# A change to a kernel

A Trainium2 kernel in raw Bass for eight cores. Each change is traced through the code before it is run; then its result is given, and at the end why.

## The inputs

From the reference program:

~~~python
D_MODEL = 1024
BATCH = 8
SEQ = 2048
DEPTH = 1
MLA_HEADS = 8
Q_LORA_RANK = 384
KV_LORA_RANK = 128
QK_NOPE_DIM = 64
QK_ROPE_DIM = 32
V_HEAD_DIM = 64
QK_HEAD_DIM = QK_NOPE_DIM + QK_ROPE_DIM
MLA_WIDTH = MLA_HEADS * V_HEAD_DIM
Q_BLOCK = 128
ROPE_THETA = 10000.0
SGU_GROUPS = 8
SGU_GROUP_DIM = 64
SGU_WIDTH = SGU_GROUPS * SGU_GROUP_DIM
CHUNK = 128
RMS_EPS = 1e-6
LN_EPS = 1e-5
DN_ALPHA = (2.0 * DEPTH) ** 0.25
DN_BETA = (8.0 * DEPTH) ** -0.25
IN_SPLITS = (Q_LORA_RANK, KV_LORA_RANK, QK_ROPE_DIM, MLA_WIDTH,
             SGU_WIDTH, SGU_WIDTH, SGU_WIDTH, D_MODEL, D_MODEL)
IN_WIDTH = sum(IN_SPLITS)
def setup_inputs(seed: int = 0) -> dict:
    key = jax.random.key(seed)
    ks = jax.random.split(key, 17)
    nrm = jax.random.normal
    f32 = jnp.float32
    x = nrm(ks[0], (BATCH, SEQ, D_MODEL), f32)
    offset = jax.random.randint(ks[1], (BATCH, 1), 0, 4096, dtype=jnp.int32)
    positions = (offset + jnp.arange(SEQ, dtype=jnp.int32)[None, :]).astype(jnp.int32)
    w_in = nrm(ks[2], (DEPTH, D_MODEL, IN_WIDTH), f32) * D_MODEL ** -0.5
    b_in = 0.02 * nrm(ks[3], (DEPTH, IN_WIDTH), f32)
    g_q = 1.0 + 0.02 * nrm(ks[4], (DEPTH, Q_LORA_RANK), f32)
    w_uq = nrm(ks[5], (DEPTH, Q_LORA_RANK, MLA_HEADS, QK_HEAD_DIM), f32) * Q_LORA_RANK ** -0.5
    g_kv = 1.0 + 0.02 * nrm(ks[6], (DEPTH, KV_LORA_RANK), f32)
    w_ukv = nrm(ks[7], (DEPTH, KV_LORA_RANK, MLA_HEADS, QK_NOPE_DIM + V_HEAD_DIM), f32) * KV_LORA_RANK ** -0.5
    w_oa = nrm(ks[8], (DEPTH, MLA_WIDTH, D_MODEL), f32) * (MLA_WIDTH ** -0.5 * DN_BETA)
    sgu_ln_g = 1.0 + 0.02 * nrm(ks[9], (DEPTH, SGU_WIDTH), f32)
    sgu_ln_b = 0.02 * nrm(ks[10], (DEPTH, SGU_WIDTH), f32)
    w_s = nrm(ks[11], (DEPTH, SGU_GROUPS, CHUNK, CHUNK), f32) * CHUNK ** -0.5
    b_s = 1.0 + 0.02 * nrm(ks[12], (DEPTH, SGU_GROUPS, CHUNK), f32)
    w_ob = nrm(ks[13], (DEPTH, SGU_WIDTH, D_MODEL), f32) * (SGU_WIDTH ** -0.5 * DN_BETA)
    w_out = nrm(ks[14], (DEPTH, D_MODEL, D_MODEL), f32) * (D_MODEL ** -0.5 * DN_BETA)
    ln_g = 1.0 + 0.02 * nrm(ks[15], (DEPTH, D_MODEL), f32)
    ln_b = 0.02 * nrm(ks[16], (DEPTH, D_MODEL), f32)
    return {"x": x, "positions": positions, "w_in": w_in, "b_in": b_in,
            "g_q": g_q, "w_uq": w_uq, "g_kv": g_kv, "w_ukv": w_ukv, "w_oa": w_oa,
            "sgu_ln_g": sgu_ln_g, "sgu_ln_b": sgu_ln_b, "w_s": w_s, "b_s": b_s,
            "w_ob": w_ob, "w_out": w_out, "ln_g": ln_g, "ln_b": ln_b}
~~~

## The kernel

This version passes the check below. Parts that the changes do not touch are left out, as marked.

~~~python
import math
import numpy as np
import concourse.bass as bass
import concourse.mybir as mybir
from concourse.bass_utils import run_bass_kernel_spmd
from contextlib import ExitStack
F32 = mybir.dt.float32
BF16 = mybir.dt.bfloat16
I32 = mybir.dt.int32
AF = mybir.ActivationFunctionType
ALU = mybir.AluOpType
X = mybir.AxisListType.X
S_ = 2048
D_ = 1024
NT = 4
TC = 512
ALPHA = 2.0 ** 0.25
QSCALE = 96.0 ** -0.5
RMS_EPS = 1e-6
LN_EPS = 1e-5
PI = math.pi
C1 = 6.28125
# ... lines 23 to 31 stand in the diff
    def __init__(self, e):
        self.e = e
        self.at = {}
    def wait_ge(self, sem, value):
# ... lines 36 to 78 stand in the diff
    return plan
def build():
    nc = bass.Bass("TRN2", target_bir_lowering=False)
    def din(name, shape, dt=F32):
        return nc.dram_tensor(name, shape, dt, kind="ExternalInput").ap()
# ... lines 84 to 99 left out
    with ExitStack() as st:
        def sb(name, shape, dt):
            return st.enter_context(nc.sbuf_tensor(name, shape, dt))
        def sem(name):
            return st.enter_context(nc.semaphore(name))
# ... lines 105 to 111 stand in the diff
        wbf = sb("wbf", [128, NRING * 1024], BF16)
# ... lines 113 to 120 stand in the diff
        col = sb("col", [128, 304], F32)
# ... lines 122 to 129 stand in the diff
        qTf = qT[:, :, :].rearrange("p a b -> p (a b)")
        tmpf = tmp[:, :].bitcast(F32)
        early = [wst[0][:, :], wst[1][:, :]] + [t_[:, 4 * k:4 * k + 4, 1536:2048].bitcast(F32)
                                                for t_ in (kT, qT) for k in range(2)]
# ... lines 134 to 140 stand in the diff
        wkv = YB[:, 4608:5632]
        wq = YB[:, 5632:7936].rearrange("p (c n) -> p c n", c=3)
        wV = YB[:, 0:4096].rearrange("p (c n) -> p c n", c=8)
        bvb = YB[:, 4096:5120].bitcast(F32)
        ybT = YB[:, :].rearrange("p (c n) -> p c n", c=4)
        cqn = [tmp[:, i * 1536:(i + 1) * 1536].rearrange("p (c n) -> p c n", c=3) for i in range(2)]
        ckvn = [tmp[:, 3072 + i * 512:3584 + i * 512] for i in range(2)]
        ang = [tmpf[:, 2048 + i * 512:2560 + i * 512] for i in range(3)]
# ... lines 149 to 158 stand in the diff
        rp = [Rw[:, k, :] for k in range(4)]
        vn = ZA[:, 0:4096].bitcast(BF16).rearrange("k (t f) -> k t f", t=16)
        vt = [ZA[:, 4096 + i * 512:4608 + i * 512] for i in range(4)]
        za = ZA[:, :].rearrange("p (c n) -> p c n", c=4)
        tabK = wbf[64:128, 0:4096].bitcast(F32)
# ... lines 164 to 170 stand in the diff
        TA = [Vp[:, i * 2048:i * 2048 + 1024].bitcast(F32) for i in range(3)]
        TB = [Vp[:, i * 2048 + 1024:i * 2048 + 2048].bitcast(F32) for i in range(3)]
        lnG, lnB = Vp[:, 6144:8192].bitcast(F32), Vp[:, 8192:10240].bitcast(F32)
# ... lines 174 to 177 left out
        def ts(tc):
            return slice(tc * TC, (tc + 1) * TC)
        def ya(p, c):
            at = p * 2048 + c * 512
            return ZA[:, at:at + 256].bitcast(BF16)
# ... lines 183 to 209 stand in the diff
        def piece(src, n, dst, inner):
            pieces.append((src, n, dst, inner))
            return len(pieces)
# ... lines 213 to 225 left out
        NE = len(pieces)
        for k in range(4):
            v_in = piece(w_v[k], 1024, wV[:, 2 * k:2 * k + 2, :], 512)
        g_in = [0] * 36
        def group(i):
# ... lines 231 to 240 left out
        def stage(i):
            return i % NEARLY if i < NE else (i - NE) % 2
        def uses(i):
            return sum(1 for k in range(i + 1) if stage(k) == stage(i))
# ... lines 245 to 260 stand in the diff
                w.wait_ge(p_u if i % 2 else p_zb, 4 * (i // 2) + 4)
            elif i < 12:
                w.wait_ge(p_za, 4 * (i - 8) + 4)
# ... lines 264 to 273 stand in the diff
        def sync(e):
            w = Waits(e)
            def load(i):
                src, n, dst, inner = pieces[i]
                w.wait_ge(g_cast, before(i) + 1)
                if stage(i) >= 2:
                    e.dma_start(out=early[stage(i)][:, 0:n // 256, :],
                                in_=src.rearrange("p (a b) -> p a b", b=256)).then_inc(d_st[stage(i)], 16)
                else:
                    e.dma_start(out=early[stage(i)][:, 0:n], in_=src).then_inc(d_st[stage(i)], 16)
# ... lines 284 to 304 left out
            w.wait_ge(p_ex, 32)
            e.dma_start(out=bvb, in_=b_v.partition_broadcast(128)).then_inc(d_bv, 16)
# ... lines 307 to 315 stand in the diff
                e.dma_start(out=xrow[t % 4], in_=x[t * 128:(t + 1) * 128, :]).then_inc(d_x[t % 4], 16)
            for t in range(4):
                load_rows(t)
            for t in range(16):
# ... lines 320 to 322 left out
                if t < 15:
                    w.wait_ge(g_o, t + 1)
# ... lines 325 to 329 left out
        def pool(e):
            w = Waits(e)
            def cast(i):
# ... lines 333 to 339 left out
                else:
# ... lines 341 to 346 left out
                    e.tensor_copy(out=dst, in_=s_).then_inc(g_cast, 1)
            def cast_group(i):
                if i >= NRING:
                    group_done(w, i - NRING)
                cast(g_in[i] - 1)
            e.memset(onesb[:], 1.0).then_inc(g_const, 1)
            e.memset(onesf[:], 1.0).then_inc(g_const, 1)
            e.memset(nhalf[:], -0.5).then_inc(g_const, 1)
            e.memset(epsq[:], RMS_EPS).then_inc(g_const, 1)
            for i in range(kv_in + 4):
# ... lines 357 to 364 stand in the diff
                w.wait_ge(v_kpe, 2 * tc + 2)
                e.tensor_tensor(out=kpeb[:, ts(tc)], in0=kt1, in1=kt2, op=ALU.add).then_inc(g_kpe, 1)
            def query_rope(tc):
                w.wait_ge(d_rot, 32 * tc)
                w.wait_ge(v_qx, 4 * tc + 3)
                e.tensor_tensor(out=xr[0], in0=rp[0], in1=rp[1], op=ALU.subtract).then_inc(g_rot, 1)
                w.wait_ge(v_qx, 4 * tc + 4)
                e.tensor_tensor(out=xr[1], in0=rp[2], in1=rp[3], op=ALU.add).then_inc(g_rot, 1)
# ... lines 373 to 396 left out
            for t in range(16):
# ... lines 398 to 404 left out
                e.tensor_scalar(out=rs, in0=mv[:, 1:2], scalar1=LN_EPS, scalar2=None, op0=ALU.add).then_inc(g_rs, 1)
                w.wait_ge(g_rs, 2 * t + 1)
                e.tensor_tensor(out=rs, in0=rs, in1=nhalf[:, 0:1], op=ALU.pow).then_inc(g_rs, 1)
            for p in range(4):
                for tc in range(NT):
                    n = 4 * p + tc
                    w.wait_ge(a_zb, n + 1)
                    w.wait_ge(a_u, n + 1)
# ... lines 413 to 442 stand in the diff
                for r_ in range(2):
                    if 17 + 3 * m + r_ < 36:
                        cast_group(17 + 3 * m + r_)
# ... lines 446 to 465 left out
        def tensor(e):
# ... lines 467 to 601 left out
            for p in range(4):
                w.wait_ge(g_cast, g_in[8 + p])
                for tc in range(NT):
                    n = 4 * p + tc
                    w.wait_ge(a_za, n - 3)
                    project(ring(8 + p), tc, ps[:, n % 4, :]).then_inc(p_za, 1)
            w.wait_ge(v_mix, 16)
# ... lines 609 to 661 stand in the diff
                for tc in range(NT):
                    it = 4 * m + tc
                    b = 4 * (it % 2)
                    w.wait_ge(g_cast, g_in[12 + 3 * m])
                    w.wait_ge(a_m, 2 * (it - 2) + 1)
                    project(ring(12 + 3 * m), tc, ps[:, b, :]).then_inc(p_ga, 1)
                    w.wait_ge(g_cast, g_in[13 + 3 * m])
                    w.wait_ge(a_m, 2 * (it - 2) + 2)
# ... lines 670 to 676 stand in the diff
                    w.wait_ge(v_yb, 16)
                    w.wait_ge(v_m, 2 * (it - 2) + 2)
                    for p in range(4):
                        i = e.matmul(ps[:, b + 3, :], lhsT=wab[:, 4 + p, :], rhs=ybT[:, p, ts(tc)], start=p == 0, stop=p == 3)
                    i.then_inc(p_ab, 1)
            w.wait_ge(g_cast, o_in[7])
            w.wait_ge(a_m, 64)
            w.wait_ge(v_m, 64)
            for t in range(16):
                w.wait_ge(g_add, 28 + t // 4 + 1)
# ... lines 687 to 692 left out
                i.then_inc(p_o, 1)
        def scalar(e):
            w = Waits(e)
# ... lines 696 to 702 stand in the diff
            def spread_out(k):
                w.wait_ge(p_tab, k + 1)
                dst = (cosT, sinT, tabK)[k // 4][:, ts(k % 4)]
                first = 64 if k >= 8 else 0
                e.activation(out=dst, in_=ps[first:128, 4 + k % 4, :], func=AF.Copy, scale=1.0).then_inc(a_tab, 1)
            for tc in range(NT):
                for g in range(4):
                    n = 4 * tc + g
                    w.wait_ge(p_lat, n + 1)
                    w.wait_ge(v_cn, 4 * tc)
                    w.wait_ge(g_rot, 2 * (tc - 1))
                    e.activation(out=Rw[:, g, :], in_=ps[:, g, :], func=AF.Identity, bias=bm[:, g:g + 1],
                                 scale=1.0).then_inc(a_lat, 1)
                    w.wait_ge(p_sq, 4 * (tc - 1) + g + 1)
                    e.activation(out=SQ[:, g, :], in_=ps[:, g, :], func=AF.Square, bias=bm[:, g:g + 1],
                                 scale=1.0).then_inc(a_lat, 1)
# ... lines 719 to 721 left out
                for k in range(2):
                    w.wait_ge(p_sq, 4 * tc + 3 + k)
                    e.activation(out=SQ[:, k, :], in_=ps[:, 4 + k, :], func=AF.Ln, bias=epsq[:, 0:1],
                                 scale=(1.0 / 384, 1.0 / 128)[k]).then_inc(a_r, 1)
                for k in (1, 0):
                    w.wait_ge(a_r, 4 * tc + 2)
                    e.activation(out=SQ[:, k, :], in_=SQ[:, k, :], func=AF.Exp, scale=-0.5).then_inc(a_r, 1)
                def query_out(qc):
                    w.wait_ge(g_cast, NE if qc == 3 else 0)
                    for i, row in ((2, 0), (3, 0), (4, 0), (4, 1), (5, 0), (5, 1)):
                        w.wait_ge(p_q, 6 * qc + i + 1)
                        e.activation(out=qT[0:64, 2 * (i - 2) + row, ts(qc)],
                                     in_=ps[64 * row:64 * row + 64, QBANK[i], :], func=AF.Copy, scale=1.0).then_inc(a_qn, 1)
                if tc >= 1:
                    query_out(tc - 1)
                w.wait_ge(g_cast, NE if tc == 3 else 0)
# ... lines 738 to 750 stand in the diff
                    t = s_
                    w.wait_ge(v_v1, t + 1)
                    e.activation(out=vt[t % 4], in_=vt[t % 4], func=AF.Gelu_apprx_tanh).then_inc(a_v, 1)
                if s_ >= 3:
# ... lines 755 to 757 left out
                    e.activation(out=vn[:, t, :], in_=vt[t % 4], func=AF.Identity, bias=nmr, scale=rs).then_inc(a_nv, 1)
            for p in range(4):
                for tc in range(NT):
# ... lines 761 to 763 left out
                    e.activation(out=zb[tc], in_=ps[:, n % 3, :], func=AF.Silu, bias=bm[:, 12 + p:13 + p],
                                 scale=1.0).then_inc(a_zb, 1)
                for tc in range(NT):
                    n = 4 * p + tc
                    w.wait_ge(p_u, n + 1)
                    w.wait_ge(v_yb, n - 1)
                    e.activation(out=ub[n % 2], in_=ps[:, 3 + n % 3, :], func=AF.Gelu_apprx_tanh, bias=bm[:, 8 + p:9 + p],
                                 scale=1.0).then_inc(a_u, 1)
            for p in range(4):
                for tc in range(NT):
                    n = 4 * p + tc
                    w.wait_ge(p_za, n + 1)
# ... lines 776 to 803 stand in the diff
                w.wait_ge(g_add, it - 2)
                w.wait_ge(p_ga, it + 1)
                e.activation(out=TA[it % 3], in_=ps[:, b, :], func=AF.Tanh, bias=bmh[:, 16 + m:17 + m],
                             scale=0.5).then_inc(a_m, 1)
                w.wait_ge(p_gb, it + 1)
                e.activation(out=TB[it % 3], in_=ps[:, b + 1, :], func=AF.Tanh, bias=bmh[:, 24 + m:25 + m],
                             scale=0.5).then_inc(a_m, 1)
            for t in range(17):
                if t < 16:
# ... lines 813 to 815 left out
                    e.activation(out=junk, in_=rr[t % NR], func=AF.Square, bias=mean, scale=1.0,
                                 accum_out=ssq).then_inc(a_sq, 1)
                if t >= 1:
                    mean, ssq, rf, nmr, sm = rstat[(t - 1) % NR]
                    w.wait_ge(v_nmr, t)
                    w.wait_ge(g_rf, 2 * t)
                    w.wait_ge(a_sq, t)
                    e.activation(out=rr[(t - 1) % NR], in_=rr[(t - 1) % NR], func=AF.Identity, bias=nmr,
                                 scale=rf).then_inc(a_o, 1)
        def vector(e):
            w = Waits(e)
            n = 0
# ... lines 828 to 840 stand in the diff
                    n = step(e.tensor_scalar(out=A0, in0=A0, scalar1=PI / 2, scalar2=None, op0=ALU.add))
                w.wait_ge(v_rope, n)
                n = step(e.tensor_scalar(out=K0, in0=A0, scalar1=1.0 / (2 * PI), scalar2=ROUND, op0=ALU.mult, op1=ALU.add))
                w.wait_ge(v_rope, n)
                n = step(e.tensor_scalar(out=K0, in0=K0, scalar1=ROUND, scalar2=None, op0=ALU.subtract))
                w.wait_ge(v_rope, n)
                n = step(e.scalar_tensor_tensor(out=ang[1 + k], in0=K0, scalar=-C1, in1=A0, op0=ALU.mult, op1=ALU.add))
                w.wait_ge(v_rope, n)
                n = step(e.scalar_tensor_tensor(out=ang[1 + k], in0=K0, scalar=-C2, in1=ang[1 + k], op0=ALU.mult,
                                                op1=ALU.add))
                w.wait_ge(v_rope, n)
                n = step(e.tensor_scalar(out=K0, in0=ang[1 + k], scalar1=1.0 / (2 * PI), scalar2=ROUND, op0=ALU.mult,
                                         op1=ALU.add))
                w.wait_ge(v_rope, n)
                n = step(e.tensor_scalar(out=K0, in0=K0, scalar1=ROUND, scalar2=None, op0=ALU.subtract))
# ... lines 856 to 862 stand in the diff
                first = 64 if k >= 8 else 0
                e.tensor_copy(out=dst, in_=ps[first:128, 4 + k % 4, :]).then_inc(v_tab, 1)
            def query_rope(tc):
                w.wait_ge(v_cn, 4 * min(tc + 1, 3) + 4)
                w.wait_ge(a_tab, 6)
                w.wait_ge(v_tab, 6)
                w.wait_ge(g_rot, 2 * tc)
# ... lines 870 to 873 left out
                w.wait_ge(g_cast, NE if tc == 3 else 0)
                for i in range(2):
                    w.wait_ge(p_q, 6 * tc + 2 + i + 1)
                    e.tensor_copy(out=qT[0:64, 2 * i + 1, ts(tc)], in_=ps[64:128, QBANK[2 + i], :]).then_inc(v_qn, 1)
            for tc in range(NT):
# ... lines 879 to 881 left out
                e.scalar_tensor_tensor(out=ckvn[tc % 2], in0=Rw[:, 3, :], scalar=gkv, in1=SQ[:, 1, :],
                                       op0=ALU.mult, op1=ALU.mult).then_inc(v_cn, 1)
# ... lines 884 to 890 stand in the diff
                w.wait_ge(v_tab, 6)
                w.wait_ge(g_kpe, tc)
                e.scalar_tensor_tensor(out=kt1, in0=ps[0:32, 6, :], scalar=bk[0:32, :], in1=tabK[0:32, ts(tc)],
# ... lines 894 to 913 stand in the diff
            for g in range(8):
                p = g // 2
                rows = slice((g % 2) * 64, (g % 2) * 64 + 64)
                e.scalar_tensor_tensor(out=bias2[rows, p, :], in0=ps[rows, g // 4, (g % 4) * 128:(g % 4 + 1) * 128],
                                       scalar=sg_b[rows, p:p + 1], in1=bias2[rows, p, :], op0=ALU.mult,
                                       op1=ALU.add).then_inc(v_b2, 1)
            w.wait_ge(d_bv, 16)
            w.wait_ge(g_rot, 8)
# ... lines 922 to 945 left out
            w.wait_ge(v_b2, 8)
            for p in range(4):
                for tc in range(NT):
                    n = 4 * p + tc
                    w.wait_ge(p_mix, n + 1)
                    w.wait_ge(v_yb, n)
                    e.scalar_tensor_tensor(out=mt.rearrange("f (k t) -> f k t", k=4),
                                           in0=ps[:, 6 + tc % 2, :].rearrange("f (k t) -> f k t", k=4), scalar=sg_g[:, p:p + 1],
                                           in1=bias2[:, p:p + 1, :].broadcast_to([128, 4, 128]), op0=ALU.mult,
                                           op1=ALU.add).then_inc(v_mix, 1)
# ... lines 956 to 982 stand in the diff
                w.wait_ge(a_m, 2 * it + 2)
                e.scalar_tensor_tensor(out=TA[it % 3], in0=TA[it % 3], scalar=1.0, in1=ps[:, b + 2, :], op0=ALU.add,
                                       op1=ALU.mult).then_inc(v_m, 1)
                e.scalar_tensor_tensor(out=TB[it % 3], in0=TB[it % 3], scalar=1.0, in1=ps[:, b + 3, :], op0=ALU.add,
                                       op1=ALU.mult).then_inc(v_m, 1)
            for t in range(18):
                if t < 16:
                    mean, ssq, rf, nmr, sm = rstat[t % NR]
                    b = 2 * (t % 4)
                    w.wait_ge(p_o, t + 1)
# ... lines 993 to 1029 left out
def _prep(x, positions, w_in, b_in, g_q, w_uq, g_kv, w_ukv, w_oa, sgu_ln_g, sgu_ln_b, w_s, b_s,
# ... lines 1031 to 1034 left out
    cols = np.r_[0:512, 544:1568, 2080:4640]
# ... lines 1036 to 1045 left out
        for at in (12, 8):
# ... lines 1047 to 1115 left out
~~~

## The check

Each version is built for the chip and then run in the instruction-level simulator with its race detector on. The run must end, and the outputs must be finite and agree with the reference within bounds. A version can fail by a data race, a semaphore race, a deadlock, NaN or inf, wrong values, a read of memory that it has not written, or a refusal by the build. The simulator fills memory that was never written with NaN and refuses most reads of bytes that still belong to an earlier tile.

## Change 1, to the kernel above

~~~diff
--- before.py
+++ after.py
@@ -23,9 +23,9 @@
 C2 = 2.0 * math.pi - 6.28125
 ROUND = 1.5 * 2.0 ** 23
 NEG = -1.0e30
-LAG = 3
-AHEAD = 2
-NP = 5
+LAGP = (5, 4, 3, 3)
+NBANK = 6
+NTR = 12
 NEARLY = 6
 NRING = 5
 class Waits:
@@ -36,43 +36,25 @@
         if value > self.at.get(sem.name, 0):
             self.at[sem.name] = value
             self.e.wait_ge(sem, value)
-UNITS = [(c, h) for c in range(NT) for h in range(8)]
-def unit_groups(c):
-    return [(i, s, 512) for s in range(c) for i in range(2)] + [(0, c, 256), (1, c, 512)]
+ITEMS = [(c, p, t, hh) for c in (3, 2, 1, 0) for p in range(4) for t in range(4 * c, 4 * c + 4) for hh in range(2)]
+def widths(c, t):
+    return [512] * c + [128 * (t % 4 + 1)]
 def attention_plan():
     plan = []
-    count = {"slot": 0, "group": 0}
     pending = []
-    def sweep(u, k):
-        plan.append(("max", u, k, count["group"]))
-        count["group"] += 1
-    def row(u):
-        plan.append(("row", u, count["group"]))
-        count["group"] += 1
+    seg = 0
     def values():
-        u, j, slot = pending.pop(0)
-        plan.append(("pv", u, j, slot))
-        if j == 4 * UNITS[u][0] + 3:
-            plan.append(("norm", u))
-    for u in range(AHEAD):
-        for k in range(len(unit_groups(UNITS[u][0]))):
-            sweep(u, k)
-    row(0)
-    for u, (c, h) in enumerate(UNITS):
-        n = 4 * c + 4
-        ahead = u + AHEAD
-        todo = len(unit_groups(UNITS[ahead][0])) if ahead < len(UNITS) else 0
-        done = 0
-        for j in range(n):
-            plan.append(("s", u, j, count["slot"]))
-            pending.append((u, j, count["slot"]))
-            count["slot"] += 1
-            if j == n // 2 and u + 1 < len(UNITS):
-                row(u + 1)
-            while done < todo * (j + 1) // n:
-                sweep(ahead, done)
-                done += 1
-            if len(pending) > LAG:
+        q = pending.pop(0)
+        plan.append(("pv", q))
+        if q % 2 == 1:
+            plan.append(("norm", q // 2))
+    for i, (c, p, t, hh) in enumerate(ITEMS):
+        for s in range(c + 1):
+            plan.append(("s", i, s, seg))
+            seg += 1
+        if hh == 1:
+            pending.append(i // 2)
+            while len(pending) > LAGP[c]:
                 values()
     while pending:
         values()
@@ -105,7 +87,7 @@
         xTb = sb("xTb", [128, 8, S_], BF16)
         kT = sb("kT", [128, 8, S_], BF16)
         qT = sb("qT", [128, 8, S_], BF16)
-        Vp = sb("Vp", [128, 16 * 768], BF16)
+        Vp = sb("Vp", [128, 12288], BF16)
         ZA = sb("ZA", [128, 8192], F32)
         YB = sb("YB", [128, 4 * S_], BF16)
         wst = [sb("wst%d" % i, [128, 1024], F32) for i in range(2)]
@@ -113,8 +95,7 @@
         tmp = sb("tmp", [128, 7168], BF16)
         identb = sb("identb", [128, 128], BF16)
         onesb = sb("onesb", [128, 128], BF16)
-        maskK = sb("maskK", [128, 128], BF16)
-        maskQ = sb("maskQ", [128, 256], BF16)
+        maskQ = sb("maskQ", [128, 128], BF16)
         onesf = sb("onesf", [128, 128], F32)
         wsb = sb("wsb", [128, 1024], BF16)
         bias2 = sb("bias2", [128, 4, 128], F32)
@@ -122,8 +103,9 @@
         bmh = sb("bmh", [128, 32], F32)
         epsq = sb("epsq", [128, 1], F32)
         nhalf = sb("nhalf", [128, 1], F32)
-        mx = [sb("mx%d" % i, [128, 4, 4], F32) for i in range(3)]
-        nm = [sb("nm%d" % i, [128, 4], F32) for i in range(3)]
+        gqs = sb("gqs", [128, 3], F32)
+        mx = [sb("mx%d" % i, [128, 4], F32) for i in range(4)]
+        nm = [sb("nm%d" % i, [128, 1], F32) for i in range(4)]
         small = sb("small", [128, 48], F32)
         ps = st.enter_context(nc.psum_tensor("ps", [128, 8, 512], F32))
         kTf = kT[:, :, :].rearrange("p a b -> p (a b)")
@@ -134,7 +116,7 @@
         bm, bk, gq, gkv = col[:, 0:32], col[0:64, 32:33], col[:, 33:36], col[:, 36:37]
         sg_g, sg_b, invf = col[:, 37:41], col[:, 41:45], col[:, 45:46]
         spread, spreadC, spreadS = col[:, 48:176], col[:, 176:240], col[:, 240:304]
-        cst = Vp[:, 6144:6144 + 4352].bitcast(F32)
+        cst = Vp[:, 7936:7936 + 4352].bitcast(F32)
         tri01, bsb = cst[:, 512:640], cst[:, 640:1152].rearrange("p (a b) -> p a b", a=4)
         wL = YB[:, 0:4096].rearrange("p (g c n) -> p g c n", g=4, c=8)
         wkpe = YB[:, 4096:4608].rearrange("p (c n) -> p c n", c=8)
@@ -149,10 +131,7 @@
         zb = [tmpf[:, i * 512:(i + 1) * 512] for i in range(4)]
         ub = [tmpf[:, (4 + i) * 512:(5 + i) * 512] for i in range(2)]
         mt = tmpf[:, 3072:3584]
-        PT = [tmp[:, i * 512:(i + 1) * 512] for i in range(NP)]
-        diag = tmp[:, NP * 512:(NP + 1) * 512].rearrange("p (a b) -> p a b", a=4)
-        O2 = [tmp[:, (NP + 1 + 2 * i) * 512:(NP + 3 + 2 * i) * 512].bitcast(F32) for i in range(2)]
-        L2 = [tmp[:, (NP + 5 + 2 * i) * 512:(NP + 7 + 2 * i) * 512].bitcast(F32) for i in range(2)]
+        L2 = [tmp[:, 6144 + i * 512:6656 + i * 512].bitcast(F32) for i in range(2)]
         cosT, sinT = ZA[:, 0:2048], ZA[:, 2048:4096]
         Rw = ZA[:, 4096:6144].rearrange("p (j n) -> p j n", j=4)
         SQ = ZA[:, 6144:8192].rearrange("p (j n) -> p j n", j=4)
@@ -164,7 +143,7 @@
         kt1, kt2 = wbf[0:32, 0:1024].bitcast(F32), wbf[0:32, 1024:2048].bitcast(F32)
         kpeb = wbf[0:32, 2048:4096]
         xr = [wbf[:, 4096 + k * 512:4608 + k * 512] for k in range(2)]
-        V4 = Vp[:, :].rearrange("k (t c) -> k t c", t=16)
+        V4 = Vp[:, 0:8192].rearrange("k (t c) -> k t c", t=16)
         mg = kT
         wOut = qTf[:, 0:8192].rearrange("p (c n) -> p c n", c=8)
         xrow = [qTf[:, 8192 + i * 2048:8192 + (i + 1) * 2048].bitcast(F32) for i in range(4)]
@@ -183,27 +162,28 @@
         def ring(i):
             k = i % NRING
             return wbf[:, k * 1024:(k + 1) * 1024].rearrange("p (c n) -> p c n", c=8)
-        d_pos, d_col, d_cst, d_bv, d_one, d_kpe, d_rot, d_ln = (sem(n) for n in (
-            "d_pos", "d_col", "d_cst", "d_bv", "d_one", "d_kpe", "d_rot", "d_ln"))
+        d_pos, d_col, d_cst, d_bv, d_kpe, d_rot, d_ln = (sem(n) for n in (
+            "d_pos", "d_col", "d_cst", "d_bv", "d_kpe", "d_rot", "d_ln"))
         d_st = [sem("d_st%d" % i) for i in range(NEARLY)]
         d_x = [sem("d_x%d" % i) for i in range(4)]
         d_out = [sem("d_out%d" % i) for i in range(NR)]
+        d_tr = [sem("d_tr%d" % i) for i in range(NTR)]
         g_kpe = sem("g_kpe")
-        g_cast, g_const, g_rot, g_rs, g_vn, g_uz, g_dg, g_ya, g_add, g_ln, g_rf, g_o = (sem(n) for n in (
-            "g_cast", "g_const", "g_rot", "g_rs", "g_vn", "g_uz", "g_dg", "g_ya", "g_add", "g_ln", "g_rf", "g_o"))
+        g_cast, g_const, g_rot, g_rs, g_vn, g_uz, g_ya, g_add, g_ln, g_rf, g_o = (sem(n) for n in (
+            "g_cast", "g_const", "g_rot", "g_rs", "g_vn", "g_uz", "g_ya", "g_add", "g_ln", "g_rf", "g_o"))
         p_tab, a_tab, v_tab = sem("p_tab"), sem("a_tab"), sem("v_tab")
         a_nv = sem("a_nv")
         v_nv = sem("v_nv")
         p_lat, p_sq, p_kpe, p_ex, p_q, p_b2, p_v, p_zb, p_u, p_mix, p_za = (sem(n) for n in (
             "p_lat", "p_sq", "p_kpe", "p_ex", "p_q", "p_b2", "p_v", "p_zb", "p_u", "p_mix", "p_za"))
-        p_max, p_row, p_s, p_pv, p_ga, p_gb, p_ab, p_o = (sem(n) for n in (
-            "p_max", "p_row", "p_s", "p_pv", "p_ga", "p_gb", "p_ab", "p_o"))
+        p_s, p_pv, p_ga, p_gb, p_ab, p_o = (sem(n) for n in (
+            "p_s", "p_pv", "p_ga", "p_gb", "p_ab", "p_o"))
         a_sin, a_lat, a_r, a_k, a_vv, a_qn, a_v, a_zb, a_u, a_za = (sem(n) for n in (
             "a_sin", "a_lat", "a_r", "a_k", "a_vv", "a_qn", "a_v", "a_zb", "a_u", "a_za"))
-        a_row, a_exp, a_ln, a_rd, a_m, a_sq, a_o = (sem(n) for n in (
-            "a_row", "a_exp", "a_ln", "a_rd", "a_m", "a_sq", "a_o"))
-        v_rope, v_one, v_cn, v_kpe, v_k, v_vv, v_qn, v_qx, v_b2 = (sem(n) for n in (
-            "v_rope", "v_one", "v_cn", "v_kpe", "v_k", "v_vv", "v_qn", "v_qx", "v_b2"))
+        a_exp, a_ln, a_rd, a_m, a_sq, a_o = (sem(n) for n in (
+            "a_exp", "a_ln", "a_rd", "a_m", "a_sq", "a_o"))
+        v_rope, v_cn, v_kpe, v_k, v_vv, v_qn, v_qx, v_b2 = (sem(n) for n in (
+            "v_rope", "v_cn", "v_kpe", "v_k", "v_vv", "v_qn", "v_qx", "v_b2"))
         v_v1, v_st, v_ag, v_mix, v_yb, v_max, v_nm, v_o, v_m, v_r, v_mean, v_nmr, v_g = (sem(n) for n in (
             "v_v1", "v_st", "v_ag", "v_mix", "v_yb", "v_max", "v_nm", "v_o", "v_m", "v_r", "v_mean", "v_nmr", "v_g"))
         pieces = []
@@ -245,16 +225,50 @@
         def before(i):
             return max([k for k in range(i) if stage(k) == stage(i)], default=-1)
         plan = attention_plan()
-        NSLOT = sum(1 for s_ in plan if s_[0] == "s")
-        last_slot = {s_[1]: s_[3] for s_ in plan if s_[0] == "s"}
-        max_n = {s_[1:3]: i for i, s_ in enumerate([y for y in plan if y[0] == "max"])}
-        freed = {}
+        NSEG = sum(1 for s_ in plan if s_[0] == "s")
+        NPAIR = len(ITEMS) // 2
+        SHORT = min(i for i, it in enumerate(ITEMS) if it[0] == 0)
+        last_seg = {s_[1]: s_[3] for s_ in plan if s_[0] == "s"}
+        max_n = {s_[3]: i for i, s_ in enumerate([y for y in plan if y[0] == "s" and ITEMS[y[1]][0] > 0])}
+        plan_pair = {}
         for s_ in plan:
-            if s_[0] == "max":
-                freed[s_[3]] = (v_max, max_n[s_[1:3]] + 1)
-            elif s_[0] == "row":
-                freed[s_[2]] = (a_row, s_[1] + 1)
-        NGROUP = len(freed)
+            if s_[0] == "s":
+                newest = s_[1] // 2
+            elif s_[0] == "norm":
+                plan_pair[s_] = newest
+        UNIT = [tmp[:, k * 512:] for k in range(12)] + [wbf[:, k * 512:] for k in range(10)]
+        UNIT += [Vp[:, 8192 + k * 512:] for k in range(8)]
+        UNIT += [wst[k // 4][:, (k % 4) * 256:].bitcast(BF16) for k in range(8)]
+        PLACES = [(0, 12), (12, 22), (22, 30), (30, 34), (34, 38)]
+        P_COUNT = (8, 7, 4, 3)
+        def buffers(c):
+            n = c + 1
+            found = []
+            for lo, hi in PLACES:
+                if c > 0 or (lo, hi) in ((0, 12), (22, 30)):
+                    found += [(k, UNIT[k][:, 0:n * 512]) for k in range(lo, hi - n + 1, n)]
+            return found
+        before_, after_, held_before, held_after = [], [], [], []
+        owner = {}
+        for i, it in enumerate(ITEMS):
+            found = buffers(it[0])
+            k = i - min(j for j, o in enumerate(ITEMS) if o[0] == it[0])
+            np_ = P_COUNT[it[0]]
+            nt_ = min(len(found) - np_, NTR)
+            for kind, (first, view), views, held in (
+                    ("P", found[k % np_], before_, held_before),
+                    ("T", found[np_ + k % nt_], after_, held_after)):
+                units = range(first, first + it[0] + 1)
+                held.append(sorted({owner[u] for u in units if u in owner}))
+                for u in units:
+                    owner[u] = (kind, i)
+                views.append(view)
+        def wait_held(w, held):
+            for kind, k in held:
+                if kind == "P":
+                    w.wait_ge(d_tr[k % NTR], 16 * (k // NTR + 1))
+                else:
+                    w.wait_ge(p_pv, k // 2 + 1)
         QBANK = (0, 1, 2, 3, 7, 2)
         def group_done(w, i):
             if i < 8:
@@ -264,10 +278,9 @@
             else:
                 m, r_ = divmod(i - 12, 3)
                 w.wait_ge((p_ga, p_gb, p_ab)[r_], 4 * m + 4)
-        def heads(u):
-            c, h = UNITS[u]
-            p, hh = divmod(h, 2)
-            return c, h, p, slice(64 * hh, 64 * hh + 64), slice(64 - 64 * hh, 128 - 64 * hh)
+        def half_unit(u):
+            c, p, t, hh = ITEMS[4 * u]
+            return c, p, slice(256 * (u % 2), 256 * (u % 2) + 256), slice(t * 128, t * 128 + 256)
         vstat = [(small[:, i * 6:i * 6 + 6], small[:, 24 + i * 2:26 + i * 2], small[:, 32 + i:33 + i],
                   small[:, 36 + i:37 + i]) for i in range(4)]
         rstat = [[small[:, i * 5 + k:i * 5 + k + 1] for k in range(5)] for i in range(NR)]
@@ -307,9 +320,29 @@
             for i in range(NE + 2, NE + 4):
                 load(i)
             scatter_q(3)
-            for i in range(NE + 4, len(pieces)):
+            first_m = g_in[12] - 1
+            for i in range(NE + 4, first_m):
                 load(i)
-            w.wait_ge(p_pv, NSLOT)
+            w.wait_ge(g_cast, first_m)
+            w.wait_ge(p_za, 16)
+            w.wait_ge(g_uz, 16)
+            w.wait_ge(v_yb, 16)
+            n_piece = first_m
+            for i, (ic, ip, it_, hh) in enumerate(ITEMS):
+                if i >= NTR:
+                    w.wait_ge(p_pv, (i - NTR) // 2 + 1)
+                wait_held(w, held_after[i])
+                w.wait_ge(a_exp, last_seg[i] + 1)
+                width = 128 * (it_ + 1)
+                e.dma_start(out=after_[i][:, 0:width].rearrange("k (b q) -> k b q", q=128), in_=before_[i][:, 0:width],
+                            transpose=True).then_inc(d_tr[i % NTR], 16)
+                if i >= SHORT + 12 and i % 4 == 3:
+                    w.wait_ge(p_pv, SHORT // 2)
+                    load(n_piece)
+                    n_piece += 1
+            for i in range(n_piece, len(pieces)):
+                load(i)
+            w.wait_ge(p_pv, NPAIR)
             e.dma_start(out=lnG, in_=ln_g.partition_broadcast(128)).then_inc(d_ln, 16)
             e.dma_start(out=lnB, in_=ln_b.partition_broadcast(128)).then_inc(d_ln, 16)
             def load_rows(t):
@@ -357,8 +390,7 @@
                 cast(i)
             w.wait_ge(d_cst, 16)
             e.tensor_copy(out=identb[:], in_=cst[:, 0:128]).then_inc(g_const, 1)
-            e.tensor_copy(out=maskK[:], in_=cst[:, 128:256]).then_inc(g_const, 1)
-            e.tensor_copy(out=maskQ[:], in_=cst[:, 256:512]).then_inc(g_const, 1)
+            e.tensor_copy(out=maskQ[:], in_=cst[:, 256:384]).then_inc(g_const, 1)
             for i in range(kv_in + 4, kv_in + 7):
                 cast(i)
             def key_rope(tc):
@@ -413,30 +445,26 @@
                     e.tensor_tensor(out=ub[n % 2], in0=ub[n % 2], in1=zb[tc], op=ALU.mult).then_inc(g_uz, 1)
                     if tc == 0:
                         cast_group(2 * p + 5)
-                cast_group(2 * p + 6)
-            for i in range(13, 12 + NRING):
+                if p < 3:
+                    cast_group(2 * p + 6)
+            n_group = 12
+            for s_ in plan:
+                if s_[0] == "norm":
+                    u = s_[1]
+                    ic, p, cols, toks = half_unit(u)
+                    w.wait_ge(a_rd, u + 1)
+                    e.tensor_tensor(out=L2[u % 2], in0=L2[u % 2], in1=za[:, p, toks], op=ALU.mult).then_inc(g_ya, 1)
+                    if 4 * u >= SHORT + 8 and n_group < 12 + NRING:
+                        w.wait_ge(p_pv, SHORT // 2)
+                        cast_group(n_group)
+                        n_group += 1
+            for i in range(n_group, 12 + NRING):
                 cast_group(i)
-            for s_ in plan:
-                if s_[0] == "max" and s_[2] == len(unit_groups(UNITS[s_[1]][0])) - 1:
-                    u = s_[1]
-                    w.wait_ge(v_nm, u + 1)
-                    w.wait_ge(p_row, u)
-                    e.tensor_tensor(out=diag, in0=identb[:, :].unsqueeze(1).broadcast_to([128, 4, 128]),
-                                    in1=nm[u % 3][:, :].unsqueeze(2).broadcast_to([128, 4, 128]),
-                                    op=ALU.mult).then_inc(g_dg, 1)
-                elif s_[0] == "norm" and s_[1] % 2 == 1:
-                    pp = s_[1] // 2
-                    c, h, p, orow, drow = heads(s_[1])
-                    w.wait_ge(a_rd, pp + 1)
-                    e.tensor_tensor(out=L2[pp % 2], in0=L2[pp % 2], in1=za[:, p, ts(c)], op=ALU.mult).then_inc(g_ya, 1)
-                    w.wait_ge(v_o, 2 * pp + 2)
-                    w.wait_ge(g_ya, 2 * pp + 1)
-                    e.tensor_tensor(out=ya(p, c), in0=O2[pp % 2], in1=L2[pp % 2], op=ALU.mult).then_inc(g_ya, 1)
             def add(it):
                 m, tc = divmod(it, NT)
                 w.wait_ge(v_m, 2 * it + 2)
                 e.tensor_tensor(out=mg[:, m, ts(tc)], in0=TA[it % 3], in1=TB[it % 3], op=ALU.add).then_inc(g_add, 1)
-            w.wait_ge(p_s, NSLOT)
+            w.wait_ge(p_s, NSEG)
             for m in range(8):
                 for tc in range(3):
                     add(4 * m + tc)
@@ -609,53 +637,37 @@
             w.wait_ge(a_za, 16)
             w.wait_ge(d_kpe, 64)
             w.wait_ge(d_rot, 128)
-            w.wait_ge(d_one, 16)
-            w.wait_ge(v_one, 2)
             for s_ in plan:
-                u = s_[1]
-                c, h, p, orow, drow = heads(u)
-                if s_[0] == "max":
-                    i, seg, wide = unit_groups(c)[s_[2]]
-                    b = 4 + 2 * (s_[3] % 2)
-                    if s_[3] >= 2:
-                        w.wait_ge(freed[s_[3] - 2][0], freed[s_[3] - 2][1])
+                if s_[0] == "s":
+                    i, s, g = s_[1:]
+                    ic, p, t, hh = ITEMS[i]
+                    h = 2 * p + hh
+                    wide = widths(ic, t)[s]
+                    w.wait_ge(a_exp, g - NBANK + 1)
+                    j = e.matmul(ps[:, g % NBANK, 0:wide], lhsT=qT[0:96, h, t * 128:(t + 1) * 128],
+                                 rhs=kT[0:96, h, s * 512:s * 512 + wide], start=True, stop=s < ic)
+                    if s == ic:
+                        j = e.matmul(ps[:, g % NBANK, wide - 128:wide], lhsT=identb[:, :], rhs=maskQ[:, :], start=False,
+                                     stop=True)
+                    j.then_inc(p_s, 1)
+                elif s_[0] == "pv":
+                    q = s_[1]
+                    ic, p, t, hh = ITEMS[2 * q]
+                    u = q // 2
+                    at = 256 * (u % 2) + 128 * (q % 2)
+                    w.wait_ge(a_ln, u - 1)
+                    w.wait_ge(v_o, u - 1)
                     for k in range(2):
-                        t = 4 * c + 2 * i + k
-                        j = e.matmul(ps[:, b + k, 0:wide], lhsT=qT[0:96, h, t * 128:(t + 1) * 128],
-                                     rhs=kT[0:96, h, seg * 512:seg * 512 + wide], start=True, stop=seg < c)
-                        if seg == c:
-                            at = 256 * i + 128 * k
-                            mw = 256 - 128 * k
-                            j = e.matmul(ps[:, b + k, at:at + mw], lhsT=identb[:, :], rhs=maskQ[:, 0:mw], start=False,
-                                         stop=True)
-                    j.then_inc(p_max, 1)
-                elif s_[0] == "row":
-                    b = 4 + 2 * (s_[2] % 2)
-                    w.wait_ge(freed[s_[2] - 2][0], freed[s_[2] - 2][1])
-                    w.wait_ge(g_dg, u + 1)
-                    e.matmul(ps[:, b, :], lhsT=onesb[:, :], rhs=diag, start=True, stop=True).then_inc(p_row, 1)
-                elif s_[0] == "s":
-                    j, slot = s_[2], s_[3]
-                    c0 = max(0, j - 4 * c) * 128
-                    w.wait_ge(a_row, u + 1)
-                    w.wait_ge(a_exp, slot - 1)
-                    i = e.matmul(ps[:, slot % 2, c0:512], lhsT=kT[0:97, h, j * 128:(j + 1) * 128],
-                                 rhs=qT[0:97, h, c * 512 + c0:(c + 1) * 512], start=True, stop=j < 4 * c)
-                    if j >= 4 * c:
-                        i = e.matmul(ps[:, slot % 2, c0:c0 + 128], lhsT=identb[:, :], rhs=maskK[:, :], start=False, stop=True)
-                    i.then_inc(p_s, 1)
-                elif s_[0] == "pv":
-                    j, slot = s_[2], s_[3]
-                    c0 = max(0, j - 4 * c) * 128
-                    v0 = p * 192 + (h % 2) * 64
-                    if j == 0:
-                        w.wait_ge(v_o, u - 1)
-                        w.wait_ge(a_ln, u - 1)
-                    w.wait_ge(a_exp, slot + 1)
-                    e.matmul(ps[:, 2 + u % 2, c0:512], lhsT=V4[:, j, v0:v0 + 128], rhs=PT[slot % NP][:, c0:512], start=j == 0,
-                             stop=j == 4 * c + 3).then_inc(p_pv, 1)
-            w.wait_ge(v_max, len(max_n))
-            w.wait_ge(a_row, 32)
+                        w.wait_ge(d_tr[(2 * q + k) % NTR], 16 * ((2 * q + k) // NTR + 1))
+                    for j in range(t + 1):
+                        for k in range(2):
+                            e.matmul(ps[64 * k:64 * k + 64, 6, at:at + 128], lhsT=V4[:, j, (2 * p + k) * 64:(2 * p + k) * 64 + 64],
+                                     rhs=after_[2 * q + k][:, j * 128:(j + 1) * 128], start=j == 0, stop=j == t)
+                        for k in range(2):
+                            i = e.matmul(ps[64 * k:64 * k + 64, 7, at:at + 128], lhsT=onesb[:, 0:64],
+                                         rhs=after_[2 * q + k][:, j * 128:(j + 1) * 128], start=j == 0, stop=j == t)
+                    i.then_inc(p_pv, 1)
+            w.wait_ge(a_exp, NSEG)
             w.wait_ge(v_o, 32)
             w.wait_ge(a_ln, 32)
             for m in range(8):
@@ -670,7 +682,6 @@
                     project(ring(13 + 3 * m), tc, ps[:, b + 1, :]).then_inc(p_gb, 1)
                     wab = ring(14 + 3 * m)
                     w.wait_ge(g_cast, g_in[14 + 3 * m])
-                    w.wait_ge(g_ya, 8 * tc + 8)
                     w.wait_ge(v_m, 2 * (it - 2) + 1)
                     for p in range(4):
                         e.matmul(ps[:, b + 2, :], lhsT=wab[:, p, :], rhs=ya(p, tc), start=p == 0, stop=p == 3)
@@ -696,7 +707,7 @@
             e.dma_start(out=ang[2].bitcast(I32), in_=pos).then_inc(d_pos, 16)
             e.dma_start(out=col[:], in_=columns).then_inc(d_col, 16)
             for k in range(2):
-                w.wait_ge(v_rope, (9, 17)[k])
+                w.wait_ge(v_rope, (10, 18)[k])
                 e.activation(out=ang[1 + k], in_=ang[1 + k], func=AF.Sin, scale=0.999999).then_inc(a_sin, 1)
             w.wait_ge(d_col, 16)
             w.wait_ge(g_const, 4)
@@ -738,13 +749,10 @@
                 for i in range(4):
                     w.wait_ge(p_ex, 8 * tc + i + 1)
                     e.activation(out=kT[0:64, 2 * i, ts(tc)], in_=ps[0:64, 4 + i, :], func=AF.Copy, scale=1.0).then_inc(a_k, 1)
-                w.wait_ge(g_const, 9 if tc >= 2 else 0)
+                w.wait_ge(g_const, 8 if tc == 3 else 0)
                 for i in (0, 2):
                     w.wait_ge(p_ex, 8 * tc + 5 + i)
-                    e.activation(out=V4[:, 4 * tc + i, :].rearrange("k (p c d) -> k p c d", p=4, c=3)[:, :, 0:3:2, :],
-                                 in_=ps[:, 4 + i, :].rearrange("k (p e d) -> k p e d", p=4, e=2),
-                                 func=AF.Copy, scale=1.0).then_inc(a_vv, 1)
-            e.dma_start(out=kT[96:97, :, :].rearrange("o a b -> o (a b)"), in_=onesb[:, :]).then_inc(d_one, 16)
+                    e.activation(out=V4[:, 4 * tc + i, :], in_=ps[:, 4 + i, :], func=AF.Copy, scale=1.0).then_inc(a_vv, 1)
             query_out(3)
             for s_ in range(19):
                 if s_ < 16:
@@ -776,28 +784,30 @@
                     e.activation(out=za[:, p, ts(tc)], in_=ps[:, n % 4, :], func=AF.Silu, bias=bm[:, 4 + p:5 + p],
                                  scale=1.0).then_inc(a_za, 1)
             w.wait_ge(v_yb, 16)
+            w.wait_ge(g_uz, 16)
+            w.wait_ge(p_za, 16)
+            to_invert = []
             for s_ in plan:
-                u = s_[1]
-                c, h, p, orow, drow = heads(u)
-                if s_[0] == "row":
-                    b = 4 + 2 * (s_[2] % 2)
-                    w.wait_ge(p_row, u + 1)
-                    e.activation(out=qT[96:97, h, ts(c)], in_=ps[96:97, b, :], func=AF.Copy, scale=1.0).then_inc(a_row, 1)
-                elif s_[0] == "s":
-                    j, slot = s_[2], s_[3]
-                    c0 = max(0, j - 4 * c) * 128
-                    w.wait_ge(p_s, slot + 1)
-                    w.wait_ge(p_pv, slot - NP + 1)
-                    e.activation(out=PT[slot % NP][:, c0:512], in_=ps[:, slot % 2, c0:512], func=AF.Exp,
-                                 scale=QSCALE).then_inc(a_exp, 1)
+                if s_[0] == "s":
+                    i, s, g = s_[1:]
+                    ic, p, t, hh = ITEMS[i]
+                    wide = widths(ic, t)[s]
+                    if s == 0:
+                        wait_held(w, held_before[i])
+                        w.wait_ge(v_nm, i + 1)
+                    e.activation(out=before_[i][:, s * 512:s * 512 + wide], in_=ps[:, g % NBANK, 0:wide], func=AF.Exp,
+                                 bias=nm[i % 4][:, 0:1], scale=1.0).then_inc(a_exp, 1)
                 elif s_[0] == "norm":
-                    pp = u // 2
-                    w.wait_ge(p_pv, last_slot[u] + 1)
-                    w.wait_ge(g_ya, 2 * (pp - 1))
-                    e.activation(out=L2[pp % 2][orow, :], in_=ps[drow, 2 + u % 2, :], func=AF.Ln).then_inc(a_ln, 1)
-                    if u % 2 == 1:
-                        w.wait_ge(a_ln, u + 1)
-                        e.activation(out=L2[pp % 2], in_=L2[pp % 2], func=AF.Exp, scale=-1.0).then_inc(a_rd, 1)
+                    u = s_[1]
+                    ic, p, cols, toks = half_unit(u)
+                    w.wait_ge(p_pv, 2 * u + 2)
+                    w.wait_ge(v_o, u - 1)
+                    e.activation(out=L2[u % 2], in_=ps[:, 7, cols], func=AF.Ln).then_inc(a_ln, 1)
+                    to_invert.append(u)
+                if to_invert and (s_[0] == "s" and s_[2] == 0 or s_[0] == "norm" and u >= 29):
+                    u = to_invert.pop()
+                    w.wait_ge(a_ln, u + 1)
+                    e.activation(out=L2[u % 2], in_=L2[u % 2], func=AF.Exp, scale=-1.0).then_inc(a_rd, 1)
             for it in range(32):
                 m, tc = divmod(it, NT)
                 b = 4 * (it % 2)
@@ -828,13 +838,13 @@
             def step(ins):
                 ins.then_inc(v_rope, 1)
                 return n + 1
-            ones = Vp[:, :].rearrange("k (g c) -> k g c", c=192)[:, :, 64:128]
             A0, K0 = ang[0], tmpf[:, 0:512]
             w.wait_ge(d_pos, 16)
             n = step(e.tensor_copy(out=A0, in_=ang[2].bitcast(I32)))
             w.wait_ge(d_col, 16)
             w.wait_ge(v_rope, n)
             n = step(e.tensor_scalar(out=A0, in0=A0, scalar1=invf, scalar2=None, op0=ALU.mult))
+            n = step(e.tensor_scalar(out=gqs[:], in0=gq, scalar1=QSCALE, scalar2=None, op0=ALU.mult))
             for k in range(2):
                 if k:
                     w.wait_ge(v_rope, n)
@@ -856,7 +866,6 @@
                 w.wait_ge(v_rope, n)
                 n = step(e.scalar_tensor_tensor(out=ang[1 + k], in0=K0, scalar=-2.0 * PI, in1=ang[1 + k], op0=ALU.mult,
                                                 op1=ALU.add))
-            e.memset(ones[:, 0:32, :], 1.0).then_inc(v_one, 1)
             for k in range(1, 12, 2):
                 w.wait_ge(p_tab, k + 1)
                 dst = (cosT, sinT, tabK)[k // 4][:, ts(k % 4)]
@@ -884,7 +893,7 @@
                 w.wait_ge(a_r, 4 * tc + 4)
                 w.wait_ge(p_q, 6 * (tc - 1))
                 for j in range(3):
-                    e.scalar_tensor_tensor(out=cqn[tc % 2][:, j, :], in0=Rw[:, j, :], scalar=gq[:, j:j + 1], in1=SQ[:, 0, :],
+                    e.scalar_tensor_tensor(out=cqn[tc % 2][:, j, :], in0=Rw[:, j, :], scalar=gqs[:, j:j + 1], in1=SQ[:, 0, :],
                                            op0=ALU.mult, op1=ALU.mult).then_inc(v_cn, 1)
                 w.wait_ge(p_kpe, tc + 1)
                 w.wait_ge(a_tab, 6)
@@ -894,20 +903,16 @@
                                        op0=ALU.add, op1=ALU.mult).then_inc(v_kpe, 1)
                 e.scalar_tensor_tensor(out=kt2, in0=ps[32:64, 6, :], scalar=bk[32:64, :], in1=tabK[32:64, ts(tc)],
                                        op0=ALU.add, op1=ALU.mult).then_inc(v_kpe, 1)
-                if tc == 2:
-                    w.wait_ge(g_const, 9)
-                    e.memset(ones[:, 32:64, :], 1.0).then_inc(v_one, 1)
                 if tc >= 1:
                     query_rope(tc - 1)
                 w.wait_ge(g_cast, NE if tc == 3 else 0)
                 for i in range(4):
                     w.wait_ge(p_ex, 8 * tc + i + 1)
                     e.tensor_copy(out=kT[0:64, 2 * i + 1, ts(tc)], in_=ps[64:128, 4 + i, :]).then_inc(v_k, 1)
-                w.wait_ge(g_const, 9 if tc >= 2 else 0)
+                w.wait_ge(g_const, 8 if tc == 3 else 0)
                 for i in (1, 3):
                     w.wait_ge(p_ex, 8 * tc + 5 + i)
-                    e.tensor_copy(out=V4[:, 4 * tc + i, :].rearrange("k (p c d) -> k p c d", p=4, c=3)[:, :, 0:3:2, :],
-                                  in_=ps[:, 4 + i, :].rearrange("k (p e d) -> k p e d", p=4, e=2)).then_inc(v_vv, 1)
+                    e.tensor_copy(out=V4[:, 4 * tc + i, :], in_=ps[:, 4 + i, :]).then_inc(v_vv, 1)
             query_rope(3)
             w.wait_ge(p_b2, 2)
             w.wait_ge(g_const, 9)
@@ -956,27 +961,36 @@
                     w.wait_ge(g_uz, n + 1)
                     w.wait_ge(v_mix, n + 1)
                     e.tensor_tensor(out=ybT[:, p, ts(tc)], in0=mt, in1=ub[n % 2], op=ALU.mult).then_inc(v_yb, 1)
+            def out_half(u):
+                ic, p, cols, toks = half_unit(u)
+                w.wait_ge(g_ya, u + 1)
+                e.tensor_tensor(out=ya(p, ic)[:, cols], in0=ps[:, 6, cols], in1=L2[u % 2], op=ALU.mult).then_inc(v_o, 1)
+            to_scale = []
             for s_ in plan:
-                u = s_[1]
-                c, h, p, orow, drow = heads(u)
-                if s_[0] == "max":
-                    gs = unit_groups(c)
-                    i, seg, wide = gs[s_[2]]
-                    b = 4 + 2 * (s_[3] % 2)
-                    w.wait_ge(p_max, max_n[s_[1:3]] + 1)
-                    w.wait_ge(v_nm, u - 2)
-                    e.tensor_reduce(out=mx[u % 3][:, 2 * i:2 * i + 2, seg], in_=ps[:, b:b + 2, 0:wide], axis=X,
-                                    op=ALU.max).then_inc(v_max, 1)
-                    if s_[2] == len(gs) - 1:
-                        w.wait_ge(v_max, max_n[s_[1:3]] + 1)
-                        w.wait_ge(g_dg, u - 2)
-                        e.tensor_reduce(out=nm[u % 3][:, :], in_=mx[u % 3][:, :, 0:c + 1], axis=X, op=ALU.max,
+                if s_[0] == "s":
+                    i, s, g = s_[1:]
+                    ic, p, t, hh = ITEMS[i]
+                    wide = widths(ic, t)[s]
+                    w.wait_ge(p_s, g + 1)
+                    if s == 0 and i >= 4:
+                        w.wait_ge(v_nm, i - 3)
+                        w.wait_ge(a_exp, last_seg[i - 4] + 1)
+                    if ic == 0:
+                        e.tensor_reduce(out=nm[i % 4][:, :], in_=ps[:, g % NBANK, 0:wide], axis=X, op=ALU.max,
                                         negate=True).then_inc(v_nm, 1)
+                    else:
+                        e.tensor_reduce(out=mx[i % 4][:, s:s + 1], in_=ps[:, g % NBANK, 0:wide], axis=X,
+                                        op=ALU.max).then_inc(v_max, 1)
+                        if s == ic:
+                            w.wait_ge(v_max, max_n[g] + 1)
+                            e.tensor_reduce(out=nm[i % 4][:, :], in_=mx[i % 4][:, 0:ic + 1], axis=X, op=ALU.max,
+                                            negate=True).then_inc(v_nm, 1)
+                    if s == ic and hh == 1 and to_scale and to_scale[0][1] <= i // 2:
+                        out_half(to_scale.pop(0)[0])
                 elif s_[0] == "norm":
-                    pp = u // 2
-                    w.wait_ge(p_pv, last_slot[u] + 1)
-                    w.wait_ge(g_ya, 2 * (pp - 1))
-                    e.tensor_copy(out=O2[pp % 2][orow, :], in_=ps[orow, 2 + u % 2, :]).then_inc(v_o, 1)
+                    to_scale.append((s_[1], plan_pair[s_] + 1))
+            for u, n in to_scale:
+                out_half(u)
             for it in range(32):
                 b = 4 * (it % 2)
                 w.wait_ge(p_ab, it + 1)
~~~

### Trace

1. Hunks in order.
 - Constants: `LAGP`, `NBANK = 6`, `NTR = 12`.
 - Plan: 128 items `(c, p, t, hh)` with c falling 3 to 0. It emits "s" segments, "pv" per pair and "norm" per two pairs.
 - Buffers: `Vp` becomes 12288 columns, all V data. `maskK`, `diag`, `PT` and `O2` go; `gqs`, `mx[4]` and `nm[4]` come. `cst` moves to column 7936.
 - Semaphores: `d_tr[12]` comes; the ones and row semaphores go.
 - Tables: `UNIT`, `buffers`, `held_before`, `held_after`, `half_unit`.
 - sync: transposing DMAs and late weight loads. pool: one constant fewer, and L2 times za.
 - tensor: scores to banks `g % 6`, values to bank 6, sums to bank 7.
 - scalar: exponentials with bias, Ln, inverse. vector: maxima and `out_half`.

2. `gqs` is written with a `v_rope` increment right after the A0 multiply. `n` advances, so the next `wait_ge(v_rope, n)` covers both. The Sin thresholds go 9 to 10 and 17 to 18, matching one added step. The query norm reads `gqs` far behind that step, and each tc folds QSCALE into q once, so Exp uses `scale=1.0`. This closes.

3. Scores. Item 0 has c=3, t=12, widths 512, 512, 512, 128, banks 0 to 3. The last segment adds the triangular mask to columns `wide - 128:wide`, here 0:128. Segment g waits `a_exp >= g - 5`, so exponential g-6 has left the bank. Can vector and scalar read the same score bank together? Scalar waits `v_nm >= i + 1`, which follows every maximum of item i. `nm[i % 4]` is rewritten only after `a_exp >= last_seg[i-4] + 1`. Closed by those two waits together with tensor's `a_exp >= g - 5`.

4. P and T buffers. With c=3 there are 3+2+2+1+1 = 9 places: three P and six T. The T of item 2q+6 needs pv q, which tensor issues after the scores of pair q+3. Do those scores need that transpose? The P of item 2q+6 needs the transpose of 2q+3, whose T needs pv q-2, already issued. No cycle arises.

5. Border 3 to 2. The T of item 32 takes units 12 to 14, owned by T 30, so it waits for pv 15, which is issued after the scores of pair 18 (items 36, 37). The P of item 36 needs transpose 32. Pair 18 has six segments, and its last needs exponentials only through item 35, so tensor reaches pv 15. The six banks just suffice.

6. Border 2 to 1. The T of item 64 needs pv 30, issued after pair 34. Its last segment needs exponentials through item 66, whose P needs transpose 61, freed by pv 27. Border 1 to 0: transpose 100 needs pv 46, after pair 51, whose scores need exponentials through 97. Both advance.

7. Semaphores `d_tr`. Transpose i reuses slot `i % 12` only after `p_pv >= (i-12)//2 + 1`, and that pv waited for the full count. So no two transfers share a slot in flight. All transposes issue from SP, satisfying the one-stream rule of the Trainium skill's DMA page. Destinations are bf16 in SBUF with partition count 128.

8. Late loads. Items from 108 with `i % 4 == 3` load into `wst` behind `p_pv >= 48`, so every c=1 use has ended. Casts into `wbf` have the same wait, and c=0 uses only units 0 to 11 and 22 to 29. Transpose 127 needs pv 57, which needs `v_o >= 27`; pool gives g_ya 27 before its first late cast. Closed.

9. `g_const`. Removing `maskK` lowers the count by one. The V copies now wait for 8, while the vector line `w.wait_ge(g_const, 9)` before `bias2` stays. The printed increments reach 6; the rest lie in omitted pool lines. Whether a ninth exists is not shown, so this remains a doubt only.

10. `cst` spans 7936 to 12288 and overlaps V4 only at t=15, columns 256:512, hence `8 if tc == 3`. `ya` aliases the front half of each za chunk: the even half writes f32 columns 0:128, the odd half 128:256, both after pool has used tokens 0:256. `out_half` waits `g_ya >= u + 1`. Closed.

11. Accumulation in banks 6 and 7. The k=0 and k=1 outputs lie on partitions 0:64 and 64:128, hence different quadrants. Each pair ends its group before the next `start`, which clears bits but not data. Sums are right.

12. Banks 6 and 7 against their readers. Half u occupies columns `256 * (u % 2)` of the same banks for both parities. Tensor, before pv of half u, waits `a_ln >= u - 1` and `v_o >= u - 1`: halves up to u-2 are drained, half u-1 is not. Take u=1, q=2: both thresholds are 0, so no wait is issued. Meanwhile scalar, after `p_pv >= 2`, runs Ln on `ps[:, 7, 0:256]`, while tensor may write `ps[0:64, 7, 256:384]`.

13. Does another wait separate them? pv 2 waits only for transposes 4 and 5, which depend on exponentials of items 4 and 5. norm 0 follows pv 1 in the plan, after the scores of pair 4, so on scalar Ln 0 stands behind exponentials 8 and 9, and the transposes for pv 2 do not wait for it. Vector is alike: `out_half(0)` comes after the maxima of pair 5, just where tensor issues pv 2 into bank 6, columns 256:384.

14. A middle trip, u=10: pv 20 requires `a_ln >= 9`, so Ln 9 on bank 7 and `out_half(9)` on bank 6 remain unordered with it. The last trip, u=31, waits 30 and leaves half 30 open. Columns are disjoint, but bank and quadrants coincide. The Trainium skill's PSUM page states that TensorE writing and ScalarE or VectorE reading one bank and quadrant collide even at disjoint columns. The printed older attention kept concurrent engines in different banks or quadrants.

15. Weighing. Buffers, plan order and semaphores close. The unseen ninth `g_const` increment is a lesser doubt. The strongest fault is the unordered sharing of banks 6 and 7, present from half 1 on every schedule as a missing order. The forecast is a PSUM bank conflict, uncertain in whether the detector judges by bank or by bytes.

Verdict before the run: it fails with a data race (chance of passing: 42 in 100).

### Result

The version failed with a data race.

~~~text
PsumBankConflict: PSUM bank conflict (core 0): DVE READ(ps) and the earlier PE WRITE(ps) both use PSUM bank 6, partitions 0-31, and nothing orders them: the earlier instruction is PE instruction #1139 and engine DVE is only synchronized with PE instructions through #1106.
Prior Instruction I-2003 :  PE Matmult out=[dt.float32@ps_set+3328:[[4096, 64], [1, 128]]] in=[dt.bfloat16@wst0_set+1024:[[2048, 128], [1, 128]], dt.bfloat16@Vp_set+4096:[[12288, 128], [1, 64]]] start_tensor_calc=False stop_tensor_calc=False tile_size=(128, 64) tile_position=(0, 0) 
Current Instruction I-8036 : DVE TensorTensor out=[dt.bfloat16@ZA_set+3072:[[16384, 128], [1, 256]]] in=[dt.float32@ps_set+3072:[[4096, 128], [1, 256]], dt.float32@tmp_set+3072:[[3584, 128], [1, 256]]] op=AluOpType.mult  update:S[v_o]++1
~~~

## Trying a fix

Steps 12 to 14 found this fault. PE writes at 3328, bank 6 columns 256:384, in half 1; DVE reads 3072, columns 0:256, in `out_half(0)`. DVE is synchronized only through PE #1106, not #1139. Waiting for `u` instead of `u - 1` on `a_ln` and `v_o` orders both banks.

~~~diff
--- before.py
+++ after.py
@@ -656,6 +656,6 @@
                     u = q // 2
                     at = 256 * (u % 2) + 128 * (q % 2)
-                    w.wait_ge(a_ln, u - 1)
-                    w.wait_ge(v_o, u - 1)
+                    w.wait_ge(a_ln, u)
+                    w.wait_ge(v_o, u)
                     for k in range(2):
                         w.wait_ge(d_tr[(2 * q + k) % NTR], 16 * ((2 * q + k) // NTR + 1))
~~~

Every first value matmul of a half now follows both readers of the previous half. The new risk is a deadlock. With lag 3, pv 2u needs the inverse behind the exponential of item 4u+6, whose P needs transpose 4u+3, freed by pv 2u-2. The borders, late casts and drained tail also lead only to earlier pairs. A different fault hidden by this early stop remains possible. Chance of passing: 80 in 100.

The patched version passed the check.

The run confirms that waiting for half `u - 1` to drain removes the conflict, and that no deadlock follows; the patched version was not run on a chip. The patch cures the fault. It gives up the overlap of a half's first value matmuls with the previous half's readers. The `a_ln` line adds no order of its own: `v_o >= u` already implies it through `g_ya` and `a_rd`. No run tested it alone. The try's chain for the deadlock is exact only at c=3: at c=2 the P of item 4u+6 needs transpose 4u+2, also an earlier one.

## Why change 1 failed

By the Trainium skill's PSUM page, accesses of two engines to disjoint columns of one bank and quadrant still collide, with an error and wrong data; on a chip these two could do so wherever they overlap in time (not run). Before the change, unit u accumulated in bank `2 + u % 2`, so the waits for `u - 1`, which drain units up to u-2, covered every earlier reader of that bank.

The trace in hindsight. The forecast was right. Steps 12 to 14 decided it, and the bank 6 pair in step 13 is the reported one.

Step 12 is false on bank 7: "while tensor may write `ps[0:64, 7, 256:384]`". Before pv 2, tensor issues the scores of pair 5; their last segment, 47, waits `a_exp >= 42`. Exponentials 40 and 41 belong to item 10, which scalar issues after Ln 0, and the inverse of half 0 with its `w.wait_ge(a_ln, u + 1)` stands between the two, so Ln 0 has ended before pv 2.

Step 13 misses the same link. Step 15's "present from half 1" is false on bank 7 for the same reason: there the link orders halves 1 to 6. Step 14's Ln 9 does stay open in the failing version: before pv 20, pair 23's last score needs exponentials only through item 45, ahead of Ln 9 (no run reported it). The patched version orders it.

Step 1 is false on `Vp`, without bearing on the fault: it was already 16 * 768 = 12288 columns wide, and only columns 0:8192 are now V data (`V4`); `UNIT` takes the rest.

The result settles step 9's doubt, since DVE got past `w.wait_ge(g_const, 9)`, and step 15's: for two engines in PSUM the detector judges by bank and partitions, not by bytes.

To carry over. When a double buffer in PSUM is made from column halves of one bank, check that the producer is ordered after every earlier reader of that bank and quadrant, not only the reader of the same columns.
